# A change to a kernel

A Trainium2 kernel in raw Bass. Each change is traced through the code before it is run; then its result is given, and at the end why.

## The inputs

From the reference program:

~~~python
D_MODEL = 2048
BATCH = 1
SEQ = 256
DEPTH = 1
HEAD_DIM = 64
SWA_Q_HEADS = D_MODEL // (2 * HEAD_DIM)
SWA_KV_HEADS = max(1, SWA_Q_HEADS // 8)
SWA_GROUP = SWA_Q_HEADS // SWA_KV_HEADS
SWA_WINDOW = 128
SWA_BLOCK = 128
MOBA_HEADS = D_MODEL // (2 * HEAD_DIM)
MOBA_BLOCK = 256
MOBA_TOPK = 3
MOBA_Q_CHUNK = 32
N_HEADS = SWA_Q_HEADS + MOBA_HEADS
D_SWA = SWA_Q_HEADS * HEAD_DIM
D_SWA_KV = SWA_KV_HEADS * HEAD_DIM
D_MOBA = MOBA_HEADS * HEAD_DIM
D_MIX = D_SWA + D_MOBA
D_QKV = D_SWA + 2 * D_SWA_KV + 3 * D_MOBA
SPLIT_POINTS = [D_SWA, D_SWA + D_SWA_KV, D_SWA + 2 * D_SWA_KV,
                D_SWA + 2 * D_SWA_KV + D_MOBA, D_SWA + 2 * D_SWA_KV + 2 * D_MOBA]
REL_BUCKETS = 32
REL_MAX_DISTANCE = 2048
N_GROUPS = 4
EXPERTS_PER_GROUP = 8
N_EXPERTS = N_GROUPS * EXPERTS_PER_GROUP
D_EXPERT = 512
EXPERT_TOPK = 2
EPS = 1e-6
NEG = -1e30
SCALE = 1.0 / math.sqrt(HEAD_DIM)
kernel_name = 'hybrid_swa_sink_moba_hmoe_adaln'
_drawn_inputs = setup_inputs
def setup_inputs(seed: int = 0) -> dict:
    key = jax.random.key(seed)
    ks = jax.random.split(key, 20)
    def nrm(k, shape, scale):
        return jax.random.normal(k, shape, jnp.float32) * scale
    d = D_MODEL
    return {
        'x': nrm(ks[0], (BATCH, SEQ, d), 1.0),
        'c': nrm(ks[1], (BATCH, d), 1.0),
        'rel_bias': nrm(ks[2], (REL_BUCKETS, N_HEADS), 0.5),
        'w_ada': nrm(ks[3], (DEPTH, d, 6 * d), 0.5 * d ** -0.5),
        'b_ada': nrm(ks[4], (DEPTH, 6 * d), 0.1),
        'norm1_g': 1.0 + nrm(ks[5], (DEPTH, d), 0.02),
        'norm2_g': 1.0 + nrm(ks[6], (DEPTH, d), 0.02),
        'w_qkv': nrm(ks[7], (DEPTH, d, D_QKV), d ** -0.5),
        'attn_sinks': nrm(ks[8], (DEPTH, SWA_Q_HEADS), 0.5),
        'swa_out_g': 1.0 + nrm(ks[9], (DEPTH, D_SWA), 0.02),
        'moba_out_g': 1.0 + nrm(ks[10], (DEPTH, D_MOBA), 0.02),
        'w_o': nrm(ks[11], (DEPTH, D_MIX, d), D_MIX ** -0.5),
        'w_group': nrm(ks[12], (DEPTH, d, N_GROUPS), d ** -0.5),
        'b_group': nrm(ks[13], (DEPTH, N_GROUPS), 0.01),
        'w_expert_router': nrm(ks[14], (DEPTH, d, N_EXPERTS), d ** -0.5),
        'b_expert_router': nrm(ks[15], (DEPTH, N_EXPERTS), 0.01),
        'w_gate': nrm(ks[16], (DEPTH, N_EXPERTS, d, D_EXPERT), d ** -0.5),
        'w_up': nrm(ks[17], (DEPTH, N_EXPERTS, d, D_EXPERT), d ** -0.5),
        'w_down': nrm(ks[18], (DEPTH, N_EXPERTS, D_EXPERT, d), D_EXPERT ** -0.5),
        'final_g': 1.0 + nrm(ks[19], (d,), 0.02),
    }
def setup_inputs(seed=0):
    import zlib
    import numpy as np
    out = dict(_drawn_inputs(seed))
    spreads = {}
    factors = {'norm1_g': 6.597,
     'norm2_g': 4.979,
     'attn_sinks': 8.0,
     'swa_out_g': 8.0,
     'moba_out_g': 8.0,
     'b_group': 8.0,
     'b_expert_router': 27.238,
     'final_g': 8.372}
    for name, (base, spread) in spreads.items():
        noise = np.random.default_rng([zlib.crc32(name.encode()), seed]).standard_normal(out[name].shape)
        drawn = base * np.exp(spread * noise) if base else spread * noise
        out[name] = __import__('jax').numpy.asarray(drawn.astype(out[name].dtype))
    for name, factor in factors.items():
        out[name] = (out[name] * factor).astype(out[name].dtype)
    return out
~~~

## The kernel

This version passes the check below. Parts that the changes do not touch are left out, as marked.

~~~python
import math
from contextlib import ExitStack
import numpy as np
import concourse.bass as bass
from concourse import mybir
F32 = mybir.dt.float32
I32 = mybir.dt.int32
ALU = mybir.AluOpType
ACT = mybir.ActivationFunctionType
AX = mybir.AxisListType
P = 128
D = 2048
T = 256
H = T // P
KT = D // P
# ... lines 16 to 22 left out
G, EPG = 4, 8
E = G * EPG
FE = 512
NR = G + E
SLOTS = 64
# ... lines 28 to 30 left out
SCALE = 1.0 / math.sqrt(HD)
RING = 8
SLOT = 4096
CW = 256
# ... lines 35 to 38 left out
UL = 384
EXP_CHUNKS = 6
# ... lines 41 to 47 left out
GROUP = ([(0, k) for k in range(4)] + [(1, k) for k in range(4)] + [(0, 4), (0, 5)] + [(2, k) for k in range(4)]
         + [(1, 4), (1, 5)] + [(3, k) for k in range(4)] + [(2, 4), (2, 5), (3, 4), (3, 5)])
GU_AT = [GROUP.index((i, 0)) for i in range(4)]
DN_AT = [GROUP.index((i, 4)) for i in range(4)]
GU_END = [k + 4 for k in GU_AT]
DN_END = [k + 2 for k in DN_AT]
C_ID, C_TRI, C_ONE = 0, P, 2 * P
C_IOTA = 3 * P
C_DG = C_IOTA + SLOTS
# ... lines 57 to 68 stand in the diff
    dist = 255 - np.arange(UL)
    line = np.zeros((BUCKETS, 2 * UL), np.float32)
    line[rel_bucket(dist), np.arange(UL)] = (dist >= 0)
# ... lines 72 to 76 left out
def stream_plan():
# ... lines 78 to 89 left out
    seen, free = {}, []
# ... lines 91 to 94 left out
def layer_kernel(nc, x, c, rel_bias, w_ada, b_ada, norm1_g, norm2_g, w_qkv, attn_sinks, swa_out_g,
# ... lines 96 to 99 left out
    PE0 = sum(who == "pe" for _, _, who in order)
    assert N0 % 2 == 0
    S0 = N0 % RING
    x_v = x[0].rearrange("(h p) n -> p h n", p=P)
# ... lines 104 to 107 left out
    gate_v = w_gate[0].rearrange("e (p t) n -> e p t n", t=KT)
    up_v = w_up[0].rearrange("e (p t) n -> e p t n", t=KT)
    down_v = w_down[0].rearrange("e (k p) n -> e p k n", p=P)
    u_scr = nc.dram_tensor("u_scr", [NH, UL], F32, kind="Internal").ap()
    m_scr = nc.dram_tensor("m_scr", [6, D], F32, kind="Internal").ap()
    with ExitStack() as ctx:
        def sb(name, n, dt=F32):
            return ctx.enter_context(nc.sbuf_tensor(name, [P, n], dt))
# ... lines 116 to 143 stand in the diff
        kTa = W[:, o:o + 2 * KVA * T].rearrange("p (b t) -> p b t", t=T)
        o += 2 * KVA * T
        L = W[:, o:o + 4 * 384].rearrange("p (b t) -> p b t", b=4)
# ... lines 147 to 153 left out
        g1b = W[:, 0:D]
        wr = W[:, o - 4 * T:o - 4 * T + KT * NR].rearrange("p (t n) -> p t n", n=NR)
        lgT = W[0:NR, o - 4 * T + KT * NR:o - 4 * T + KT * NR + T]
# ... lines 157 to 169 stand in the diff
        ones = cst[:, C_ONE:C_ONE + P]
        iota = cst[:, C_IOTA:C_IOTA + SLOTS]
# ... lines 172 to 178 stand in the diff
        g1T, goT, g2T = small(KT), small(KT), small(KT)
        g1goT = sm[:, at[0] - 3 * KT:at[0] - KT]
        A1, B1, A2, B2 = small(KT), small(KT), small(KT), small(KT)
        sink = small(NHA)
# ... lines 183 to 189 stand in the diff
        assert KT * NR + T + NR <= 4 * T
        rt_at = [RT0]
        def rt(*dims):
            n = int(np.prod(dims))
            v = W[:, rt_at[0]:rt_at[0] + n]
            rt_at[0] += n
            names = "abc"[:len(dims)]
            if len(dims) == 1:
                return v
            spec = "p (" + " ".join(names) + ") -> p " + " ".join(names)
            return v.rearrange(spec, **dict(zip(names, dims)))
# ... lines 201 to 209 stand in the diff
        pe_chunk = sem("pe_chunk")
        ab_ok = sem("ab_ok")
        brow_in = sem("brow_in")
        kz = sem("kz")
        u_ps, u_ok, u_out = sem("u_ps"), sem("u_ok"), sem("u_out")
        ss_ok, ms_ok, rt_ok, id_ok = sem("ss_ok"), sem("ms_ok"), sem("rt_ok"), sem("id_ok")
        tr_ps, tr_act, tr_dve = sem("tr_ps"), sem("tr_act"), sem("tr_dve")
        aff_act, aff_dve = sem("aff_act"), sem("aff_dve")
        silu_e, silu_c = sem("silu_e"), sem("silu_c")
        accd, mod_ps, mod_ok, mod_out, mod_in = sem("accd"), sem("mod_ps"), sem("mod_ok"), sem("mod_out"), sem("mod_in")
        qkv_ok = sem("qkv_ok")
        s_ps, lg_ok, nm_ok, p_ok, sum_ok = sem("s_ps"), sem("lg_ok"), sem("nm_ok"), sem("p_ok"), sem("sum_ok")
        pn_ok, pt_ps, pt_ok, y_ps, y_ok, sq_ok, yss_ps = (sem("pn_ok"), sem("pt_ps"), sem("pt_ok"), sem("y_ps"),
                                                          sem("y_ok"), sem("sq_ok"), sem("yss_ps"))
        yms_ok, yrt_ok, yn_ok = sem("yms_ok"), sem("yrt_ok"), sem("yn_ok")
        x1_ok, x1_ss, xr_ok = sem("x1_ok"), sem("x1_ss"), sem("xr_ok")
        rw_in = sem("rw_in")
        rl_ps, rl_ok, rt_ps, pos_ps, mem_ok, ge_in, ge_ok, e2_in, e2_ok = (
            sem("rl_ps"), sem("rl_ok"), sem("rt_ps"), sem("pos_ps"), sem("mem_ok"), sem("ge_in"),
            sem("ge_ok"), sem("e2_in"), sem("e2_ok"))
        routed = sem("routed")
        eq_ok, sel_ok = sem("eq_ok"), sem("sel_ok")
# ... lines 232 to 240 stand in the diff
        v_ch, a_ch = sem("v_ch"), sem("a_ch")
        def on_ring(eng, kind, i):
            n = number[kind, i]
            eng.wait_ge(landed[n % RING], 16 * (n // RING + 1))
# ... lines 245 to 247 left out
            def link(ins):
                n[0] += 1
                ins.then_inc(s, 1)
                eng.wait_ge(s, n[0])
# ... lines 252 to 262 left out
        def quadrant_rows(pt_):
            return bass.AP(b_ada.tensor, b_ada.offset + pt_ * D, [[512, 4], [0, 32], [1, 512]])
# ... lines 265 to 278 stand in the diff
            def load(n, dst, src):
                if n >= RING:
                    who, count = free_at[n - RING]
                    read_by(sp, who, count)
                sp.dma_start(dst, src).then_inc(landed[n % RING], 16)
            for n, (kind, i, _) in enumerate(order):
                s = slot(n % RING)
                if kind in ("ada", "adv"):
                    src = ada_v[:, 2 * i[1]:2 * i[1] + 2, i[0] * D:(i[0] + 1) * D]
# ... lines 288 to 290 left out
                elif kind == "bias":
                    if i == 0:
                        sp.wait_ge(u_out, 16)
                    src = bass.AP(u_scr.tensor, u_scr.offset + i * 16 * UL, [[1, P], [UL, 16], [1, T]])
# ... lines 295 to 299 left out
            def expert_chunk(e, k, s):
                if k < 4:
                    v = (gate_v, up_v)[k % 2]
                    t0 = (k // 2) * (KT // 2)
                    return (slot(s).rearrange("p (t n) -> p t n", n=FE), v[e, :, t0:t0 + KT // 2, :])
                return (slot(s).rearrange("p (t n) -> p t n", n=D), down_v[e, :, 2 * (k - 4):2 * (k - 4) + 2, :])
            for m in range(EXP_CHUNKS * E):
                if m < RING:
                    read_by(sp, *free_at[N0 + m - RING])
                else:
                    sp.wait_ge(pe_chunk, PE0 + m - RING + 1)
# ... lines 311 to 330 stand in the diff
                sp.dma_start(out_v[:, h, n0:n0 + D // 2], acc[:, h, n0:n0 + D // 2]).then_inc(o_out, 16)
            sp.wait_ge(o_out, 16 * 2 * H)
        @block.gpsimd
        def _(pool):
            pool.dma_start(line, line_d).then_inc(line_in, 16)
            pool.dma_start(relb, rel_bias).then_inc(line_in, 16)
# ... lines 337 to 342 stand in the diff
            for i, pt_ in enumerate(MADE[2:]):
                pool.wait_ge(mod_ok, i + 2 if i else 1)
# ... lines 345 to 350 stand in the diff
                    pool.dma_start(rb[:, G:NR], bass.AP(b_router.tensor, b_router.offset, [[0, P], [1, E]])).then_inc(rw_in, 16)
                pool.dma_start(brow, quadrant_rows(pt_)).then_inc(brow_in, 16)
                pool.wait_ge(mod_ok, i + 3)
                rows = bass.AP(mrow.tensor, mrow.offset, [[mrow.ap[0][0] * 32, 4], [1, 512]])
                pool.dma_start(m_scr[pt_].rearrange("(q n) -> q n", q=4), rows).then_inc(mod_out, 16)
                pool.wait_ge(mod_out, 16 * (i + 1))
# ... lines 357 to 367 stand in the diff
            act.wait_ge(c_in, 16)
            A.activation(cE, cT, ACT.Exp, scale=-1.0).then_inc(silu_e, 1)
            act.wait_ge(x_in, 16)
# ... lines 371 to 377 stand in the diff
                act.wait_ge(tr_ps, i + 1)
                A.activation(hT[:, 2 * i:2 * i + 2, :], PS[:, i % 4, :].rearrange("p (k t) -> p k t", k=2),
                             ACT.Copy).then_inc(tr_act, 1)
# ... lines 381 to 383 left out
            for t in range(0, KT, 2):
                A.activation(hT[:, t, :], hT[:, t, :], ACT.Identity, scale=A1[:, t:t + 1],
                             bias=B1[:, t:t + 1]).then_inc(aff_act, 1)
            for cc in range(QKV_CHUNKS):
                act.wait_ge(pe_chunk, 2 * ADA_CHUNKS + cc + 1)
                ps = PS[:, cc % 4, :]
                ps2 = ps.rearrange("p (b t) -> p b t", b=2)
                if cc < NQ or BQ <= cc < BK:
                    b0 = cc * CPB if cc < NQ else NHA // 2 + (cc - BQ) * CPB
                    back = bass.AP(ps.tensor, ps.offset + P - 1, [list(ps.ap[0]), [P, 2 * CPB], [-1, P]])
                    A.activation(qT[:, b0:b0 + CPB, :].rearrange("p b (h t) -> p (b h) t", h=H), back, ACT.Copy,
                                 scale=SCALE).then_inc(qkv_ok, 1)
# ... lines 396 to 402 left out
                elif cc < BV:
                    b0 = (cc - BK) * CPB
                    for r in range(2):
                        dst = kTb[64 * r:64 * r + 64, 2 * b0 + r:2 * b0 + r + 3:2, :]
# ... lines 407 to 411 left out
            def exps(h):
                act.wait_ge(nm_ok, h + 1)
                A.activation(L[:, h % 4, 0:T], L[:, h % 4, 0:T], ACT.Exp, bias=nmx[:, h, 0:1],
                             accum_out=psum_[:, h, 0:1])
                last = A.activation(L[:, h % 4, T:384], L[:, h % 4, T:384], ACT.Exp, bias=nmx[:, h, 1:2],
                                    accum_out=psum_[:, h, 1:2])
# ... lines 418 to 425 left out
            def squares(b):
# ... lines 427 to 429 left out
                A.activation(sq[:, b % 2 * T:(b % 2 + 1) * T], yT[:, b, :], ACT.Square).then_inc(sq_ok, 1)
# ... lines 431 to 438 left out
                    squares((h - 5) // 2)
            act.wait_ge(yms_ok, 1)
# ... lines 441 to 447 stand in the diff
                    last = A.activation(sq[:, h * CW:(h + 1) * CW], x1[:, h, cc * CW:(cc + 1) * CW],
                                        ACT.Square, accum_out=part[:, h, cc:cc + 1])
# ... lines 450 to 453 left out
            A.activation(rstd, rstd, ACT.Sqrt).then_inc(rt_ok, 1)
            act.wait_ge(ab_ok, 2)
            for i in range(0, KT // 2, 2):
                act.wait_ge(tr_ps, KT // 2 + i + 1)
                for r in range(2):
                    t = 2 * i + r
                    last = A.activation(h2T[:, t, :], PS[:, i % 4, r * T:(r + 1) * T], ACT.Identity,
                                        scale=A2[:, t:t + 1], bias=B2[:, t:t + 1])
                last.then_inc(tr_act, 1)
            act.wait_ge(rl_ps, 1)
            A.activation(lgT, PS[0:NR, 4, 0:T], ACT.Copy).then_inc(rl_ok, 1)
            act.wait_ge(ge_in, 1)
# ... lines 466 to 515 stand in the diff
                A.activation(rstd[:, h:h + 1], rstd[:, h:h + 1], ACT.Sqrt).then_inc(f_r, 1)
        @block.vector
        def _(dve):
# ... lines 519 to 527 left out
            V.tensor_tensor(u_sb, PS[0:NH, 7, 0:UL], line[:, UL:2 * UL], ALU.add).then_inc(u_ok, 1)
            dve.wait_ge(ss_ok, H)
            V.tensor_scalar(rstd, ssum, 1.0 / D, EPS, ALU.mult, ALU.add).then_inc(ms_ok, 1)
# ... lines 531 to 684 left out
            by_group(R_mem, R_t8).then_inc(mem_ok, 1)
# ... lines 686 to 695 left out
            link(V.tensor_tensor(R_o1, R_o1, R_o2, ALU.add))
            link(by_group(gates, R_o1))
            dve.wait_ge(pos_ps, 1)
# ... lines 699 to 719 stand in the diff
                for k in range(2 * 4):
                    h, ch = k // 4, k % 4
                    dve.wait_ge(sc_ps, 8 * p + k + 1)
                    a = acc[:, h, 512 * ch:512 * ch + 512]
# ... lines 724 to 796 stand in the diff
                link(V.reduce_sum(ssum[:, h:h + 1], part[:, h, 0:4], axis=AX.X))
                V.tensor_scalar(rstd[:, h:h + 1], ssum[:, h:h + 1], 1.0 / D, EPS, ALU.mult, ALU.add).then_inc(f_rt, 1)
                dve.wait_ge(f_r, h + 1)
                link(V.reciprocal(rstd[:, h:h + 1], rstd[:, h:h + 1]))
                for n0 in (0, D // 2):
                    a = acc[:, h, n0:n0 + D // 2]
                    V.scalar_tensor_tensor(a, a, rstd[:, h:h + 1], fgb[:, n0:n0 + D // 2], ALU.mult, ALU.mult).then_inc(o_ok, 1)
        @block.tensor
        def _(pe):
            mm = nc.tensor.matmul
            pe.wait_ge(line_in, 32)
            mm(PS[0:NH, 7, 0:UL], relb, line[:, 0:UL], start=True, stop=True).then_inc(u_ps, 1)
            def transposes(rows, done_act, done_dve):
                for i in range(KT // 2):
                    if i >= 4:
                        pe.wait_ge(tr_act, done_act(i - 4))
                        if done_dve(i - 4):
                            pe.wait_ge(tr_dve, done_dve(i - 4))
                    for r in range(2):
                        for h in range(H):
                            last = mm(PS[:, i % 4, r * T + h * P:r * T + (h + 1) * P],
                                      rows(h, 2 * i + r), idr[:, h * P:(h + 1) * P],
                                      start=True, stop=True)
                    last.then_inc(tr_ps, 1)
            pe.wait_ge(vrow_in, 48)
            pe.wait_ge(cst_in, 16)
# ... lines 823 to 829 stand in the diff
                    pe.wait_ge(landed[j], 16 * i + 16)
                    w = slot(j).rearrange("p (t n) -> p t n", t=2)
# ... lines 832 to 835 left out
                    last.then_inc(pe_chunk, 1)
# ... lines 837 to 913 left out
            for cc in range(WO_CHUNKS):
# ... lines 915 to 923 left out
                last.then_inc(pe_chunk, 1)
# ... lines 925 to 931 left out
            last.then_inc(rl_ps, 1)
            sum_part(3)
            pe.wait_ge(rl_ok, 1)
            for h in range(H):
# ... lines 936 to 947 stand in the diff
                return s
            def scatter(p):
                pe.wait_ge(selT_ok, p + 1)
                pe.wait_ge(yd_ok, 4 * p + 4)
                for k in range(8):
                    h, ch = k // 4, k % 4
                    pe.wait_ge(acc_ok, 8 * p + max(1, k))
                    mm(PS[:, 6 + k % 2, :], selT[:, h * P:(h + 1) * P], yd[:, 512 * ch:512 * ch + 512],
                       start=True, stop=True).then_inc(sc_ps, 1)
            def sel_transpose(p, pi):
# ... lines 958 to 976 stand in the diff
                        w = ring[:, s * SLOT:(s + 2) * SLOT].rearrange("p (m t n) -> p m t n", m=2, n=FE)
                        for t in range(KT // 2):
# ... lines 979 to 985 stand in the diff
                    pe.wait_ge(hid_ok, 4 * g + i + 1)
                    for b in range(2):
                        last = nc.tensor.transpose(PS[:, 3, b * P:(b + 1) * P], hid[:, b * P:(b + 1) * P], ident)
                    last.then_inc(hd_ps, 1)
                def down(i):
# ... lines 991 to 993 left out
                    for j in range(2):
                        w = slot(chunk_at(g, DN_AT[i] + j)).rearrange("p (b n) -> p b n", b=2)
                        for b in range(2):
                            for i2 in range(2):
                                for q in range(2):
                                    ch = 2 * i2 + q
                                    last = mm(PS[64 * q:64 * q + 64, 4 + i2, :], hidT[:, b, 64 * j:64 * j + 64],
# ... lines 1001 to 1006 stand in the diff
                down(0)
# ... lines 1008 to 1014 left out
                down(2)
# ... lines 1016 to 1055 stand in the diff
def kernel(**inputs):
    import numpy as _np
# ... lines 1058 to 1073 left out
~~~

## The check

Each version is built for the chip and then run in the instruction-level simulator with its race detector on. The run must end, and the outputs must be finite and agree with the reference within bounds. A version can fail by a data race, a semaphore race, a deadlock, NaN or inf, wrong values, a read of memory that it has not written, or a refusal by the build. The simulator fills memory that was never written with NaN and refuses most reads of bytes that still belong to an earlier tile.

## Change 1, to the kernel above

~~~diff
--- before.py
+++ after.py
@@ -57,12 +57,15 @@
 C_DE = C_DG + G
 C_REV = C_DE + EPG
 C_N = C_REV + P
+PAIRS = 2 * T
+ROUNDS = T // SLOTS
 def constants():
-    c = np.zeros((P, C_N), np.float32)
+    c = np.zeros((P, C_N + PAIRS), np.float32)
     c[:, C_ID:C_ID + P] = np.eye(P)
     c[:, C_TRI:C_TRI + P] = np.triu(np.ones((P, P)), 1)
     c[:, C_ONE:C_ONE + P] = 1.0
     c[:, C_IOTA:C_IOTA + SLOTS] = np.arange(SLOTS)
+    c[:, C_N:C_N + PAIRS] = np.arange(PAIRS)
     c[:, C_DG:C_DG + G] = np.arange(G, 0, -1)
     c[:, C_DE:C_DE + EPG] = np.arange(EPG, 0, -1)
     c[:, C_REV:C_REV + P] = np.eye(P)[::-1]
@@ -116,28 +119,30 @@
         def sem(name):
             return ctx.enter_context(nc.semaphore(name))
         ring = sb("ring", RING * SLOT)
-        r1 = sb("r1", H * D)
-        r2 = sb("r2", H * D)
+        r12 = sb("r12", 2 * H * D + SLOTS)
+        r1, r2 = r12[:, 0:H * D], r12[:, H * D:2 * H * D]
         r3 = sb("r3", H * D)
         W = sb("W", 7424)
         cst = sb("cst", C_N)
         vrow = sb("vrow", P)
-        gy = sb("gy", H * CW)
+        gysq = sb("gysq", H * CW + 2 * T)
+        gy, sq = gysq[:, 0:H * CW], gysq[:, H * CW:H * CW + 2 * T]
         idr = sb("idr", H * P)
-        sq = sb("sq", 2 * T)
-        sm = sb("sm", 640)
+        sm = sb("sm", 576)
         ovi = sb("ovi", 1, I32)
+        base_i = sb("base_i", ROUNDS * E, I32)
         PS = ctx.enter_context(nc.psum_tensor("PS", [P, 8, 512], F32))
         def slot(s):
             return ring[:, s * SLOT:(s + 1) * SLOT]
-        x1 = r1[:, :].rearrange("p (h n) -> p h n", h=H)
-        qT = r1[:, :].rearrange("p (b t) -> p b t", t=T)
-        hT = r2[:, :].rearrange("p (k t) -> p k t", t=T)
+        x0 = r1.rearrange("p (h n) -> p h n", h=H)
+        qT = r1.rearrange("p (b t) -> p b t", t=T)
+        hT = r2.rearrange("p (k t) -> p k t", t=T)
         yT = hT
         kTb = r3[:, :].rearrange("p (b t) -> p b t", t=T)
-        h2T = kTb
-        acc = r3[:, :].rearrange("p (h n) -> p h n", h=H)
-        fgb = r2[:, 0:D]
+        h2T = qT
+        x1 = r3[:, :].rearrange("p (h n) -> p h n", h=H)
+        acc = x1
+        hTc = r12[:, 0:KT * PAIRS].rearrange("p (k n) -> p k n", n=PAIRS)
         VW = (KVA + NHB) * HD
         v_sb = W[:, 0:H * VW].rearrange("p (h n) -> p h n", h=H)
         o = H * VW
@@ -157,13 +162,16 @@
         RT0 = o
         yd = W[:, 0:D]
         EQ = W[:, 2048:2560].rearrange("p (h n) -> p h n", h=H)
-        selr = W[:, 2560:3072].rearrange("p (h n) -> p h n", h=H)
-        selg = W[:, 3072:3584].rearrange("p (h n) -> p h n", h=H)
-        selT = W[:, 3584:3840]
-        ex, den, rc, sg, hid = [W[:, 3840 + T * i:3840 + T * (i + 1)] for i in range(5)]
+        selg = W[:, 3584:4096].rearrange("p (h n) -> p h n", h=H)
+        selT = W[:, 4096:4352]
+        ex, hid = [W[:, 4352 + T * i:4352 + T * (i + 1)] for i in range(2)]
         hidT = W[:, 5120:5376].rearrange("p (b n) -> p b n", b=2)
         g2b = W[:, 5376:5376 + D]
         junk = W[:, 0:D]
+        hE = [v.rearrange("p (k n) -> p k n", n=SLOTS) for v in (gysq[:, :], W[:, 2560:3584])]
+        iota_pairs = W[:, 6400:6400 + PAIRS]
+        selc = W[:, 0:2 * PAIRS].rearrange("p (h n) -> p h n", h=H)
+        cntT = W[0:E, 2 * PAIRS:2 * PAIRS + P]
         ident = cst[:, C_ID:C_ID + P]
         rev = cst[:, C_REV:C_REV + P]
         tri = cst[:, C_TRI:C_TRI + P]
@@ -172,7 +180,7 @@
         at = [0]
         def small(n):
             at[0] += n
-            assert at[0] <= 640
+            assert at[0] <= 576
             return sm[:, at[0] - n:at[0]]
         ssum, rstd = small(H), small(H)
         cT, cE = small(KT), small(KT)
@@ -183,7 +191,6 @@
         nmx, psum_, rden = (small(NH * 2).rearrange("p (h t) -> p h t", t=2) for _ in range(3))
         esink = small(NHA * 2).rearrange("p (h t) -> p h t", t=2)
         part = small(H * WO_CHUNKS).rearrange("p (h c) -> p h c", h=H)
-        over = small(H * E).rearrange("p (h e) -> p h e", h=H)
         posx, gatex = (small(H * (E + 4)).rearrange("p (h e) -> p h e", h=H) for _ in range(2))
         posm, gates = posx[:, :, 0:E], gatex[:, :, 0:E]
         rb = W[:, RT0 - 4 * T + KT * NR + T:RT0 - 4 * T + KT * NR + T + NR]
@@ -201,9 +208,10 @@
         R_lg, R_goh, R_t4, R_ge, R_x = rt(H, NR), rt(H, G), rt(H, G), rt(H, G), rt(H, G, EPG)
         R_in, R_in2, R_o1, R_o2, R_t8 = (rt(H, EPG) for _ in range(5))
         R_gm, R_v1, R_v2, R_m, R_e2, R_w1 = (rt(H) for _ in range(6))
-        R_mem = rt(H, E)
-        F_h = slot(6).rearrange("p (k t) -> p k t", t=T)
-        F_ex, F_hid, F_hT, F_y = (slot(7)[:, i * FE:(i + 1) * FE] for i in range(4))
+        R_mem, R_dst = rt(H, E), rt(H, E)
+        R_d1, R_d2 = rt(H), rt(H)
+        FG = (S0 + EXP_CHUNKS * E - RING) % RING
+        fgb, sqr = slot(FG)[:, 0:D], r12[:, 0:512]
         x_in, cst_in, small_in, line_in = sem("x_in"), sem("cst_in"), sem("small_in"), sem("line_in")
         c_in, brow1_in, vrow_in, vec_ps, mc_ps, mc_ok = (sem(n) for n in ("c_in", "brow1_in", "vrow_in", "vec_ps", "mc_ps", "mc_ok"))
         landed = [sem(f"landed{s}") for s in range(RING)]
@@ -232,9 +240,9 @@
         ga_ps, hg_act, hg_dve = sem("ga_ps"), sem("hg_act"), sem("hg_dve")
         ex_ok, silu_st, hid_ok, hd_ps, hidT_ok = sem("ex_ok"), sem("silu_st"), sem("hid_ok"), sem("hd_ps"), sem("hidT_ok")
         st_ps, selT_ok, yd_ok, sc_ps, acc_ok = sem("st_ps"), sem("selT_ok"), sem("yd_ok"), sem("sc_ps"), sem("acc_ok")
-        fb_in, fb_up, fb_ex, fb_hid, fb_tps, fb_tok, fb_dn, fb_acc, fb_ht, fb_hps, fb_link = (
-            [sem(f"fb{i}") for i in range(11)])
-        fb_y = sem("fb_y")
+        cnt_ps, cnt_ok, base_ps, base_ok, gat_ok, win_ok, pairs_in, pad_ok, shift_ok = (
+            sem("cnt_ps"), sem("cnt_ok"), sem("base_ps"), sem("base_ok"), sem("gat_ok"), sem("win_ok"),
+            sem("pairs_in"), sem("pad_ok"), sem("shift_ok"))
         fg_in = sem("fg_in")
         fin_in, f_ss, f_ms, f_rt, f_r, o_ok, o_out = (sem("fin_in"), sem("f_ss"), sem("f_ms"), sem("f_rt"),
                                                     sem("f_r"), sem("o_ok"), sem("o_out"))
@@ -265,14 +273,14 @@
         @block.sync
         def _(sp):
             sp.dma_start(cT, c[0].rearrange("(p t) -> p t", t=KT)).then_inc(c_in, 16)
-            sp.dma_start(cst[:, :], cst_d).then_inc(cst_in, 16)
+            sp.dma_start(cst[:, :], cst_d[:, 0:C_N]).then_inc(cst_in, 16)
             for pt_, dst in ((SH1, brow), (SC1, sq[:, :])):
                 sp.dma_start(dst, quadrant_rows(pt_)).then_inc(brow1_in, 16)
             sp.dma_start(vrow[0:KT, :], norm1_g[0].rearrange("(t p) -> t p", p=P)).then_inc(vrow_in, 16)
             for i, v in enumerate((swa_out_g, moba_out_g)):
                 sp.dma_start(vrow[KT + i * KT // 2:KT + (i + 1) * KT // 2, :],
                              v[0].rearrange("(t p) -> t p", p=P)).then_inc(vrow_in, 16)
-            sp.dma_start(x1, x_v).then_inc(x_in, 16)
+            sp.dma_start(x0, x_v).then_inc(x_in, 16)
             def read_by(sp, who, count):
                 s, each = {"pe": (pe_chunk, 1), "dve": (accd, 2), "bias": (lg_ok, NH // 2), "x": (xr_ok, 1)}[who]
                 sp.wait_ge(s, each * count)
@@ -311,20 +319,23 @@
                 i, k = GROUP[m % 24]
                 dst, src = expert_chunk(4 * (m // 24) + i, k, (S0 + m) % RING)
                 sp.dma_start(dst, src).then_inc(landed[(S0 + m) % RING], 16)
-            sp.wait_ge(pe_chunk, PE0 + EXP_CHUNKS * E)
+            def final_gain():
+                sp.dma_start(fgb, bass.AP(final_g.tensor, final_g.offset, [[0, P], [1, D]])).then_inc(fg_in, 16)
+            sp.wait_ge(pe_chunk, PE0 + EXP_CHUNKS * E - RING + 1)
+            final_gain()
             sp.wait_ge(routed, 1)
             n_over = sp.value_load(ovi[0:1, 0:1], min_val=0, max_val=1)
             with sp.If(n_over > 0):
-                with sp.Fori(0, E) as e:
-                    sp.wait_ge(fb_dn, 8 * e + 1)
-                    for k in range(4):
-                        v = (gate_v, up_v)[k % 2]
-                        t0 = (k // 2) * (KT // 2)
-                        sp.dma_start(slot(k).rearrange("p (t n) -> p t n", n=FE),
-                                     v[e, :, t0:t0 + KT // 2, :]).then_inc(fb_in, 16)
-                    for k in range(2):
-                        sp.dma_start(slot(4 + k).rearrange("p (t n) -> p t n", n=D),
-                                     down_v[e, :, 2 * k:2 * k + 2, :]).then_inc(fb_in, 16)
+                sp.wait_ge(fg_in, 16)
+                with sp.Fori(1, ROUNDS) as r:
+                    with sp.Fori(0, E // 4) as g:
+                        for m in range(24):
+                            sp.wait_ge(pe_chunk, PE0 + EXP_CHUNKS * E * r + 24 * g + m - RING + 1)
+                            i, k = GROUP[m]
+                            dst, src = expert_chunk(bass.ds(4 * g + i, 1), k, (S0 + m) % RING)
+                            sp.dma_start(dst, src).then_inc(landed[(S0 + m) % RING], 16)
+                sp.wait_ge(pe_chunk, PE0 + ROUNDS * EXP_CHUNKS * E)
+                final_gain()
             for k in range(2 * H):
                 h, n0 = k // 2, k % 2 * (D // 2)
                 sp.wait_ge(o_ok, k + 1)
@@ -337,6 +348,7 @@
             pool.dma_start(g2T, norm2_g[0].rearrange("(p t) -> p t", t=KT)).then_inc(small_in, 16)
             pool.dma_start(sink, bass.AP(attn_sinks.tensor, attn_sinks.offset, [[0, P], [1, NHA]])).then_inc(small_in, 16)
             nc.gpsimd.memset(r3[:, :], 0.0).then_inc(kz, 1)
+            nc.gpsimd.memset(r12[:, KT * PAIRS:KT * PAIRS + SLOTS], 0.0).then_inc(pad_ok, 1)
             nc.gpsimd.memset(W[:, H * VW:H * VW + 2 * KVA * T], 0.0).then_inc(kz, 1)
             pool.wait_ge(u_ok, 1)
             pool.dma_start(u_scr, u_sb).then_inc(u_out, 16)
@@ -345,6 +357,7 @@
                 if pt_ == G2:
                     pool.wait_ge(y_ok, NH // 2)
                     pool.dma_start(g1b, bass.AP(m_scr.tensor, m_scr.offset + G1 * D, [[0, P], [1, D]])).then_inc(mod_in, 16)
+                    pool.dma_start(iota_pairs, cst_d[:, C_N:C_N + PAIRS]).then_inc(pairs_in, 16)
                     pool.dma_start(wr[:, :, 0:G], w_group[0].rearrange("(p t) n -> p t n", t=KT)).then_inc(rw_in, 16)
                     pool.dma_start(wr[:, :, G:NR], w_router[0].rearrange("(p t) n -> p t n", t=KT)).then_inc(rw_in, 16)
                     pool.dma_start(rb[:, 0:G], bass.AP(b_group.tensor, b_group.offset, [[0, P], [1, G]])).then_inc(rw_in, 16)
@@ -357,11 +370,26 @@
                 if pt_ not in (G1, G2):
                     dst = {SH2: B2, SC2: A2}[pt_]
                     pool.dma_start(dst, m_scr[pt_].rearrange("(p t) -> p t", t=KT)).then_inc(mod_in, 16)
-            pool.wait_ge(rl_ps, 1)
-            nc.gpsimd.tensor_copy(r3[:, :], r1[:, :]).then_inc(acc_ok, 1)
+            pool.wait_ge(gat_ok, H)
             pool.dma_start(g2b, bass.AP(m_scr.tensor, m_scr.offset + G2 * D, [[0, P], [1, D]])).then_inc(fin_in, 16)
-            pool.wait_ge(pe_chunk, PE0 + 24 * (E // 4 - 1) + GU_END[3])
-            pool.dma_start(fgb, bass.AP(final_g.tensor, final_g.offset, [[0, P], [1, D]])).then_inc(fg_in, 16)
+            def windows(r, g):
+                for i in range(4):
+                    first = pool.value_load(base_i[0:1, bass.ds(E * r + 4 * g + i, 1)], min_val=0, max_val=PAIRS)
+                    free = GU_END[i - 2] if i > 1 else GU_END[i + 2] - 24
+                    pool.wait_ge(pe_chunk, PE0 + EXP_CHUNKS * E * r + 24 * g + free)
+                    span = bass.AP(hTc.tensor, hTc.offset + first, [list(hTc.ap[0]), [PAIRS, KT], [1, SLOTS]])
+                    nc.gpsimd.tensor_copy(hE[i % 2], span).then_inc(win_ok, 1)
+            pool.wait_ge(pad_ok, 1)
+            pool.wait_ge(base_ok, ROUNDS)
+            pool.wait_ge(hg_act, KT // 2)
+            pool.wait_ge(hg_dve, KT // 2)
+            with pool.Fori(0, E // 4) as g:
+                windows(0, g)
+            n_over = pool.value_load(ovi[0:1, 0:1], min_val=0, max_val=1)
+            with pool.If(n_over > 0):
+                with pool.Fori(1, ROUNDS) as r:
+                    with pool.Fori(0, E // 4) as g:
+                        windows(r, g)
         @block.scalar
         def _(act):
             A = nc.scalar
@@ -371,7 +399,7 @@
             for h in range(H):
                 if h:
                     act.wait_ge(ss_ok, h)
-                A.activation(junk, x1[:, h, :], ACT.Square, accum_out=ssum[:, h:h + 1]).then_inc(ss_ok, 1)
+                A.activation(junk, x0[:, h, :], ACT.Square, accum_out=ssum[:, h:h + 1]).then_inc(ss_ok, 1)
             act.wait_ge(ms_ok, 1)
             A.activation(rstd, rstd, ACT.Sqrt).then_inc(rt_ok, 1)
             for i in range(0, KT // 2, 2):
@@ -441,7 +469,7 @@
             A.activation(sq[:, :], sq[:, :], ACT.Sqrt).then_inc(yrt_ok, 1)
             act.wait_ge(s_ps, NH)
             xs = on_ring(act, "x", 0)
-            A.activation(r1[:, :], xs, ACT.Copy).then_inc(xr_ok, 1)
+            A.activation(r3[:, :], xs, ACT.Copy).then_inc(xr_ok, 1)
             for cc in range(WO_CHUNKS):
                 act.wait_ge(x1_ok, cc + 1)
                 for h in range(H):
@@ -466,50 +494,47 @@
             A.activation(R_ge, R_ge, ACT.Exp).then_inc(ge_ok, 1)
             act.wait_ge(e2_in, 1)
             A.activation(R_e2, R_e2, ACT.Exp).then_inc(e2_ok, 1)
-            def hg_evac(g):
-                for i in range(0, KT // 2, 2):
-                    act.wait_ge(ga_ps, 8 * g + i + 1)
-                    for t in (2 * i, 2 * i + 1):
-                        last = A.activation(hT[:, t, :], PS[:, 2, t % 2 * T:(t % 2 + 1) * T], ACT.Identity,
-                                            scale=A2[:, t:t + 1], bias=B2[:, t:t + 1])
-                    last.then_inc(hg_act, 1)
+            act.wait_ge(cnt_ps, 1)
+            A.activation(cntT, PS[0:E, 6, 0:P], ACT.Copy).then_inc(cnt_ok, 1)
+            for t in range(0, KT, 2):
+                act.wait_ge(ga_ps, t + 1)
+                A.activation(hTc[:, t, :], PS[:, t % 4, :], ACT.Identity, scale=A2[:, t:t + 1],
+                             bias=B2[:, t:t + 1]).then_inc(hg_act, 1)
             def selT_evac(p):
                 act.wait_ge(st_ps, p + 1)
                 A.activation(selT, PS[:, 2, 0:T], ACT.Copy).then_inc(selT_ok, 1)
-            with act.Fori(0, E // 4) as g:
-                hg_evac(g)
+            def expert_group(q):
                 def exp_gate(i):
-                    act.wait_ge(pe_chunk, PE0 + 24 * g + GU_END[i])
+                    act.wait_ge(pe_chunk, PE0 + 24 * q + GU_END[i])
                     if i:
-                        act.wait_ge(hid_ok, 4 * g + i)
+                        act.wait_ge(hid_ok, 4 * q + i)
                     A.activation(ex, PS[:, i % 2, 0:T], ACT.Exp, scale=-1.0).then_inc(ex_ok, 1)
                 def hidT_evac(i):
-                    act.wait_ge(hd_ps, 4 * g + i + 1)
+                    act.wait_ge(hd_ps, 4 * q + i + 1)
                     A.activation(hidT, PS[:, 3, 0:T].rearrange("p (b n) -> p b n", b=2), ACT.Copy).then_inc(hidT_ok, 1)
                 exp_gate(0)
-                selT_evac(2 * g)
+                selT_evac(2 * q)
                 exp_gate(1)
                 hidT_evac(0)
                 exp_gate(2)
                 hidT_evac(1)
                 exp_gate(3)
                 hidT_evac(2)
-                selT_evac(2 * g + 1)
+                selT_evac(2 * q + 1)
                 hidT_evac(3)
+            with act.Fori(0, E // 4) as g:
+                expert_group(g)
             act.wait_ge(routed, 1)
             n_over = act.value_load(ovi[0:1, 0:1], min_val=0, max_val=1)
             with act.If(n_over > 0):
-                with act.Fori(0, E) as e:
-                    for h in range(H):
-                        act.wait_ge(fb_up, 2 * e + h + 1)
-                        A.activation(F_ex, PS[:, 0, :], ACT.Exp, scale=-1.0).then_inc(fb_ex, 1)
-                        act.wait_ge(fb_tps, 2 * e + h + 1)
-                        A.activation(F_hT, PS[:, 2, :], ACT.Copy).then_inc(fb_tok, 1)
-                act.wait_ge(fb_acc, 8 * E)
+                with act.Fori(1, ROUNDS) as r:
+                    with act.Fori(0, E // 4) as g:
+                        expert_group(E // 4 * r + g)
+                act.wait_ge(acc_ok, 4 * E * ROUNDS + 1)
             for h in range(H):
                 for ch in range(4):
                     act.wait_ge(acc_ok, 8 * (E // 2 - 1) + 4 * h + ch + 2)
-                    A.activation(F_ex, acc[:, h, 512 * ch:512 * ch + 512], ACT.Square,
+                    A.activation(sqr, acc[:, h, 512 * ch:512 * ch + 512], ACT.Square,
                                  accum_out=part[:, h, ch:ch + 1]).then_inc(f_ms, 1)
                     act.wait_ge(f_ms, 4 * h + ch + 1)
                 act.wait_ge(f_rt, h + 1)
@@ -699,21 +724,35 @@
             link(V.scalar_tensor_tensor(posm, PS[:, 7, 0:H * E].rearrange("p (h e) -> p h e", h=H), 1.0, R_mem,
                                         ALU.add, ALU.mult))
             link(V.tensor_scalar(posm, posm, -1.0, None, ALU.add))
-            link(V.scalar_tensor_tensor(over, posm, float(SLOTS), gates, ALU.is_ge, ALU.mult))
             link(V.reduce_max(R_m[:, 0:1], PS[:, 7, H * E:(H + 1) * E], axis=AX.X))
             link(V.tensor_scalar(R_m[:, 1:2], R_m[:, 0:1], float(SLOTS), None, ALU.is_gt))
             V.tensor_copy(ovi[:, :], R_m[:, 1:2]).then_inc(routed, 1)
+            dve.sem_inc(acc_ok, 1)
+            dve.wait_ge(base_ps, 1)
+            first = PS[:, 5, 0:E]
+            link(V.tensor_tensor(R_dst, posm, first.unsqueeze(1).to_broadcast([P, H, E]), ALU.add))
+            link(V.tensor_tensor(R_dst, R_dst, R_mem, ALU.mult))
+            link(V.reduce_max(R_d1, R_dst, axis=AX.X))
+            link(V.reduce_sum(R_d2, R_dst, axis=AX.X))
+            link(V.tensor_tensor(R_d2, R_d2, R_d1, ALU.subtract))
+            dve.wait_ge(pairs_in, 16)
+            for h in range(H):
+                link(V.tensor_scalar(selc[:, h], iota_pairs, R_d1[:, h:h + 1], None, ALU.is_equal))
+                link(V.scalar_tensor_tensor(selc[:, h], iota_pairs, R_d2[:, h:h + 1], selc[:, h], ALU.is_equal, ALU.max))
+                V.tensor_scalar(selc[:, h], selc[:, h], rstd[:, h:h + 1], None, ALU.mult).then_inc(gat_ok, 1)
+            for r in range(ROUNDS):
+                V.tensor_scalar(base_i[:, E * r:E * (r + 1)], first, float(SLOTS * r), float(PAIRS), ALU.add,
+                                ALU.min).then_inc(base_ok, 1)
             dve.wait_ge(routed, 1)
-            def build_sel(g):
+            def build_sel(g, n):
                 shape = [P, 4, SLOTS]
                 for h in range(H):
                     pos4 = posx[:, h, bass.ds(4 * g, 4)].unsqueeze(2).to_broadcast(shape)
                     V.tensor_tensor(EQ[:, h].rearrange("p (e s) -> p e s", e=4), pos4,
                                     iota.unsqueeze(1).to_broadcast(shape), ALU.is_equal).then_inc(eq_ok, 1)
-                dve.wait_ge(eq_ok, 2 * g + 2)
+                dve.wait_ge(eq_ok, 2 * n + 2)
                 for h in range(H):
                     gt4 = gatex[:, h, bass.ds(4 * g, 4)].unsqueeze(2).to_broadcast(shape)
-                    V.tensor_scalar(selr[:, h], EQ[:, h], rstd[:, h:h + 1], None, ALU.mult).then_inc(sel_ok, 1)
                     V.tensor_tensor(selg[:, h].rearrange("p (e s) -> p e s", e=4),
                                     EQ[:, h].rearrange("p (e s) -> p e s", e=4), gt4, ALU.mult).then_inc(sel_ok, 1)
             def acc_add(p):
@@ -724,73 +763,53 @@
                     V.tensor_tensor(a, a, PS[:, 6 + k % 2, :], ALU.add).then_inc(acc_ok, 1)
             def silu_up(g, i):
                 dve.wait_ge(ex_ok, 4 * g + i + 1)
-                V.tensor_scalar_add(den, ex, 1.0).then_inc(silu_st, 1)
+                V.tensor_scalar_add(ex, ex, 1.0).then_inc(silu_st, 1)
                 dve.wait_ge(silu_st, 12 * g + 3 * i + 1)
-                V.reciprocal(rc, den).then_inc(silu_st, 1)
+                V.reciprocal(ex, ex).then_inc(silu_st, 1)
                 dve.wait_ge(silu_st, 12 * g + 3 * i + 2)
-                V.tensor_tensor(sg, rc, PS[:, i % 2, 0:T], ALU.mult).then_inc(silu_st, 1)
+                V.tensor_tensor(ex, ex, PS[:, i % 2, 0:T], ALU.mult).then_inc(silu_st, 1)
                 dve.wait_ge(silu_st, 12 * g + 3 * i + 3)
                 if i:
                     dve.wait_ge(hd_ps, 4 * g + i)
-                V.tensor_tensor(hid, sg, PS[:, i % 2, T:2 * T], ALU.mult).then_inc(hid_ok, 1)
+                V.tensor_tensor(hid, ex, PS[:, i % 2, T:2 * T], ALU.mult).then_inc(hid_ok, 1)
             def result(g, i):
                 dve.wait_ge(pe_chunk, PE0 + 24 * g + DN_END[i])
-                if i == 0:
-                    dve.wait_ge(fin_in, 16)
                 ydv = yd.rearrange("p (i q n) -> p i q n", i=2, q=2)
                 g2v = g2b.rearrange("p (i q n) -> p i q n", i=2, q=2)
                 for q in range(2):
                     rows = slice(64 * q, 64 * q + 64)
                     V.tensor_tensor(ydv[64 * (i % 2):64 * (i % 2) + 64, :, q, :], PS[rows, 4:6, :],
                                     g2v[rows, :, q, :], ALU.mult).then_inc(yd_ok, 1)
-            build_sel(0)
+            build_sel(0, 0)
+            for t in range(1, KT, 2):
+                dve.wait_ge(ga_ps, t + 1)
+                V.tensor_scalar(hTc[:, t, :], PS[:, t % 4, :], A2[:, t:t + 1], B2[:, t:t + 1], ALU.mult,
+                                ALU.add).then_inc(hg_dve, 1)
+            dve.wait_ge(fin_in, 16)
+            def expert_group(g, q, n):
+                silu_up(q, 0)
+                silu_up(q, 1)
+                result(q, 0)
+                silu_up(q, 2)
+                result(q, 1)
+                acc_add(2 * q)
+                silu_up(q, 3)
+                result(q, 2)
+                dve.wait_ge(st_ps, 2 * q + 2)
+                build_sel(g + 1, n + 1)
+                result(q, 3)
+                acc_add(2 * q + 1)
             with dve.Fori(0, E // 4) as g:
-                for i in range(1, KT // 2, 2):
-                    dve.wait_ge(ga_ps, 8 * g + i + 1)
-                    for t in (2 * i, 2 * i + 1):
-                        last = V.tensor_scalar(hT[:, t, :], PS[:, 3, t % 2 * T:(t % 2 + 1) * T], A2[:, t:t + 1],
-                                               B2[:, t:t + 1], ALU.mult, ALU.add)
-                    last.then_inc(hg_dve, 1)
-                silu_up(g, 0)
-                silu_up(g, 1)
-                result(g, 0)
-                silu_up(g, 2)
-                result(g, 1)
-                acc_add(2 * g)
-                silu_up(g, 3)
-                result(g, 2)
-                dve.wait_ge(st_ps, 2 * g + 2)
-                build_sel(g + 1)
-                result(g, 3)
-                acc_add(2 * g + 1)
+                expert_group(g, g, g)
             n_over = dve.value_load(ovi[0:1, 0:1], min_val=0, max_val=1)
             with dve.If(n_over > 0):
-                for i in range(KT // 2):
-                    dve.wait_ge(fb_hps, i + 1)
-                    for r in range(2):
-                        t = 2 * i + r
-                        V.tensor_scalar(F_h[:, t, :], PS[:, 3 + i % 2, r * T:(r + 1) * T], A2[:, t:t + 1],
-                                        B2[:, t:t + 1], ALU.mult, ALU.add).then_inc(fb_ht, 1)
-                with dve.Fori(0, E) as e:
-                    for h in range(H):
-                        dve.wait_ge(fb_ex, 2 * e + h + 1)
-                        V.tensor_scalar_add(F_ex, F_ex, 1.0).then_inc(fb_link, 1)
-                        dve.wait_ge(fb_link, 6 * e + 3 * h + 1)
-                        V.reciprocal(F_ex, F_ex).then_inc(fb_link, 1)
-                        dve.wait_ge(fb_link, 6 * e + 3 * h + 2)
-                        V.tensor_tensor(F_ex, F_ex, PS[:, 0, :], ALU.mult).then_inc(fb_link, 1)
-                        dve.wait_ge(fb_link, 6 * e + 3 * h + 3)
-                        V.tensor_tensor(F_hid, F_ex, PS[:, 1, :], ALU.mult).then_inc(fb_hid, 1)
-                        for ch in range(4):
-                            dve.wait_ge(fb_dn, 8 * e + 4 * h + ch + 2)
-                            a = acc[:, h, 512 * ch:512 * ch + 512]
-                            V.tensor_tensor(F_y, PS[:, 3 + ch, :], g2b[:, 512 * ch:512 * ch + 512],
-                                            ALU.mult).then_inc(fb_y, 1)
-                            dve.wait_ge(fb_y, 8 * e + 4 * h + ch + 1)
-                            V.scalar_tensor_tensor(a, F_y, over[:, h, bass.ds(e, 1)], a,
-                                                   ALU.mult, ALU.add).then_inc(fb_acc, 1)
-                            dve.wait_ge(fb_acc, 8 * e + 4 * h + ch + 1)
-                dve.wait_ge(fb_acc, 8 * E)
+                with dve.Fori(1, ROUNDS) as r:
+                    V.tensor_scalar(posx, posx, -float(SLOTS), None, ALU.add).then_inc(shift_ok, 1)
+                    dve.wait_ge(shift_ok, r)
+                    build_sel(0, (E // 4 + 1) * r)
+                    with dve.Fori(0, E // 4) as g:
+                        expert_group(g, E // 4 * r + g, (E // 4 + 1) * r + g)
+                dve.wait_ge(fg_in, 32)
             dve.wait_ge(fg_in, 16)
             for h in range(H):
                 dve.wait_ge(f_ms, 4 * h + 4)
@@ -823,7 +842,7 @@
             mm(PS[:, 5, 0:2 * KT], vrow[0:2 * KT, :], ident[0:2 * KT, 0:2 * KT], start=True, stop=True).then_inc(vec_ps, 1)
             pe.wait_ge(id_ok, H)
             pe.wait_ge(x_in, 16)
-            transposes(lambda h, t: x1[:, h, t * P:(t + 1) * P], lambda i: (i + 2) // 2, lambda i: (i + 1) // 2)
+            transposes(lambda h, t: x0[:, h, t * P:(t + 1) * P], lambda i: (i + 2) // 2, lambda i: (i + 1) // 2)
             pe.wait_ge(silu_c, 1)
             with pe.Fori(0, 2) as i:
                 for j in range(ADA_CHUNKS):
@@ -936,12 +955,24 @@
                 last = mm(PS[:, 5, h * NR:(h + 1) * NR], lgT[:, h * P:(h + 1) * P], ident[0:NR, 0:NR], start=True, stop=True)
             last.then_inc(rt_ps, 1)
             pe.wait_ge(mem_ok, 1)
+            mm(PS[0:E, 6, 0:P], R_mem[:, 0], ones, start=True, stop=False)
+            mm(PS[0:E, 6, 0:P], R_mem[:, 1], ones, start=False, stop=True).then_inc(cnt_ps, 1)
             mm(PS[:, 7, 0:E], tri, R_mem[:, 0], start=True, stop=True)
             mm(PS[:, 7, E:2 * E], tri, R_mem[:, 1], start=True, stop=False)
             mm(PS[:, 7, E:2 * E], ones, R_mem[:, 0], start=False, stop=True)
             mm(PS[:, 7, 2 * E:3 * E], ones, R_mem[:, 0], start=True, stop=False)
             mm(PS[:, 7, 2 * E:3 * E], ones, R_mem[:, 1], start=False, stop=True).then_inc(pos_ps, 1)
-            pe.wait_ge(routed, 1)
+            pe.wait_ge(cnt_ok, 1)
+            mm(PS[:, 5, 0:E], cntT, tri[0:E, 0:E], start=True, stop=True).then_inc(base_ps, 1)
+            pe.wait_ge(gat_ok, H)
+            for t in range(KT):
+                if t >= 4:
+                    pe.wait_ge((hg_act, hg_dve)[t % 2], t // 2 - 1)
+                for h in range(H):
+                    last = mm(PS[:, t % 4, :], x1[:, h, t::KT], selc[:, h], start=(h == 0), stop=(h == H - 1))
+                last.then_inc(ga_ps, 1)
+            pe.wait_ge(hg_act, KT // 2)
+            pe.wait_ge(hg_dve, KT // 2)
             def chunk_at(g, m):
                 s = (S0 + m) % RING
                 pe.wait_ge(landed[s], 16 * (N0 // RING + 1 + (S0 + m) // RING) + 48 * g)
@@ -958,19 +989,9 @@
                 for h in range(H):
                     last = nc.tensor.transpose(PS[:, 2, h * P:(h + 1) * P], selg[:, h, pi * P:(pi + 1) * P], ident)
                 last.then_inc(st_ps, 1)
-            with pe.Fori(0, E // 4) as g:
-                pe.wait_ge(sel_ok, 4 * g + 4)
-                for i in range(KT // 2):
-                    if i >= 2:
-                        pe.wait_ge((hg_act, hg_dve)[i % 2], 4 * g + i // 2)
-                    for r in range(2):
-                        for h in range(H):
-                            last = mm(PS[:, 2 + i % 2, r * T:(r + 1) * T], x1[:, h, 2 * i + r::KT], selr[:, h],
-                                      start=(h == 0), stop=(h == H - 1))
-                    last.then_inc(ga_ps, 1)
-                pe.wait_ge(hg_act, 4 * g + 4)
-                pe.wait_ge(hg_dve, 4 * g + 4)
+            def expert_group(g, n):
                 def gate_up(i):
+                    pe.wait_ge(win_ok, 4 * g + i + 1)
                     for half in range(2):
                         s = chunk_at(g, GU_AT[i] + 2 * half)
                         chunk_at(g, GU_AT[i] + 2 * half + 1)
@@ -979,7 +1000,7 @@
                             k = half * (KT // 2) + t
                             for j in range(2):
                                 last = mm(PS[64 * j:64 * j + 64, i % 2, :].rearrange("p (m n) -> p m n", m=2),
-                                          hT[:, k, i * SLOTS:(i + 1) * SLOTS], w[:, :, t, 256 * j:256 * j + 256],
+                                          hE[i % 2][:, k], w[:, :, t, 256 * j:256 * j + 256],
                                           start=(k == 0), stop=(k == KT - 1))
                         last.then_inc(pe_chunk, 2)
                 def hid_transpose(i):
@@ -1001,6 +1022,7 @@
                                               w[:, b, 512 * ch:512 * ch + 512], start=(j + b == 0), stop=(j + b == 2))
                         last.then_inc(pe_chunk, 1)
                 gate_up(0)
+                pe.wait_ge(sel_ok, 2 * n + 2)
                 sel_transpose(2 * g, 0)
                 gate_up(1)
                 hid_transpose(0)
@@ -1016,40 +1038,14 @@
                 hid_transpose(3)
                 down(3)
                 scatter(2 * g + 1)
+            with pe.Fori(0, E // 4) as g:
+                expert_group(g, g)
+            pe.wait_ge(routed, 1)
             n_over = pe.value_load(ovi[0:1, 0:1], min_val=0, max_val=1)
             with pe.If(n_over > 0):
-                pe.wait_ge(acc_ok, 8 * E // 2 + 1)
-                for i in range(KT // 2):
-                    if i >= 2:
-                        pe.wait_ge(fb_ht, 2 * (i - 1))
-                    for r in range(2):
-                        for h in range(H):
-                            last = mm(PS[:, 3 + i % 2, r * T + h * P:r * T + (h + 1) * P], x1[:, h, 2 * i + r::KT],
-                                      idr[:, h * P:(h + 1) * P], start=True, stop=True)
-                    last.then_inc(fb_hps, 1)
-                pe.wait_ge(fb_ht, KT)
-                pe.sem_inc(fb_dn, 1)
-                with pe.Fori(0, E) as e:
-                    pe.wait_ge(fb_in, 96 * e + 96)
-                    for h in range(H):
-                        for m in range(2):
-                            for t in range(KT):
-                                w = slot(2 * (t // 8) + m).rearrange("p (t n) -> p t n", n=FE)
-                                last = mm(PS[:, m, :], F_h[:, t, h * P:(h + 1) * P], w[:, t % 8, :],
-                                          start=(t == 0), stop=(t == KT - 1))
-                        last.then_inc(fb_up, 1)
-                        pe.wait_ge(fb_hid, 2 * e + h + 1)
-                        for k in range(4):
-                            last = nc.tensor.transpose(PS[:, 2, k * P:(k + 1) * P], F_hid[:, k * P:(k + 1) * P], ident)
-                        last.then_inc(fb_tps, 1)
-                        pe.wait_ge(fb_tok, 2 * e + h + 1)
-                        for ch in range(4):
-                            for k in range(4):
-                                w = slot(4 + k // 2).rearrange("p (b n) -> p b n", b=2)
-                                last = mm(PS[:, 3 + ch, :], F_hT[:, k * P:(k + 1) * P],
-                                          w[:, k % 2, 512 * ch:512 * ch + 512], start=(k == 0), stop=(k == 3))
-                            last.then_inc(fb_dn, 1)
-                        pe.wait_ge(fb_acc, 8 * e + 4 * h + 4)
+                with pe.Fori(1, ROUNDS) as r:
+                    with pe.Fori(0, E // 4) as g:
+                        expert_group(E // 4 * r + g, (E // 4 + 1) * r + g)
 _INS = ['x', 'c', 'rel_bias', 'w_ada', 'b_ada', 'norm1_g', 'norm2_g', 'w_qkv', 'attn_sinks', 'swa_out_g',
         'moba_out_g', 'w_o', 'w_group', 'b_group', 'w_expert_router', 'b_expert_router', 'w_gate', 'w_up',
         'w_down', 'final_g']
~~~

### Trace

1. Hunks in order.
   - Constants: 512 extra columns in the DRAM constant only.
   - Buffers: `r12` (8256) holds `r1`, `r2` and a 64-column pad; `gysq` joins `gy` and `sq`; `sm` is 576; `base_i` is new; `x1`=`acc`=`r3`, `h2T`=`qT`, `hTc` spans `r12`.
   - W views: `selg`, `selT`, `ex`, `hid` move; `hE[1]`, `iota_pairs`, `selc`, `cntT` are new.
   - Small tiles: `over` goes; `R_dst`, `R_d1`, `R_d2` come; `fgb` sits in ring slot FG.
   - Semaphores: the fb set goes; cnt, base, gat, win, pairs, pad and shift come.
   - SP: repeat rounds reload all experts. Pool: windows into `hE`. ACT: `cntT` and half of `hTc`. DVE: pair indices, `selc`, `base_i`, the rest of `hTc`. PE: counts, bases, one gather, rounds.

2. Space. Float counts: ring 32768, r12 8256, r3 4096, W 7424, cst 588, vrow 128, gysq 1024, idr 256, sm 576, ovi 1, base_i 128. The sum is 55245 words, 220980 bytes. The old sum is 220468 bytes. Both are below 229376 (224 KiB) and above 208 KiB, so the passing build does not enforce the latter on these tiles. Growth is 512 bytes. `sm` shrinks by 64 and `over` was 2*32=64, so the assert holds.

3. Does `x1` in `r3` overwrite live keys? ACT writes `r3` after `act.wait_ge(s_ps, NH)`, when all score matmuls reading `kTb` and `qT` are done. `h2T` then reuses `qT`. The acc copy is gone, but acc starts as x1 itself. The gather reads x1 on PE before any scatter, and `acc_add` waits `sc_ps`, so it is not disturbed.

4. Counts. `R_mem[:, h]` (K=128, M=32) times ones (N=128) gives expert counts in bank 6. ACT copies them to W[0:32, 1024:1152] after `cnt_ps`; `selc` is 0:1024, so they do not overlap. `tri` is strictly upper, so bank 5 gets the exclusive prefix on every partition. Bank 5's logits were read by DVE before `mem_ok`. DVE reads `first` until the `base_i` writes, and PE reuses bank 5 only in `down`, after `hid_ok`, which is later on DVE.

5. Pair index. `R_dst=(posm+first)*R_mem` is 0 for non-members. With two members, max gives one and sum minus max the other; a destination of 0 leaves d2=0, which is right. The top-2 construction of `R_mem` is left out. `link` waits between the steps. The total is 512 pairs, the width of `iota_pairs`.

6. Could `g2b` (W 5376:7424) land on live routing data or on `iota_pairs` (6400:6912)? Pool waits `gat_ok, H`, the last `selc` instruction, after which DVE reads neither. The `iota_pairs` load follows `y_ok` at NH//2. Its placement against RT0 depends on left-out constants in `o`; the printed lines give no conflict.

7. Gather. t=4 needs `hg_act`>=1 (bank 0), t=5 `hg_dve`>=1 (bank 1), t=15 `hg_dve`>=6, which is t=11 evacuated from bank 3. PE then waits 8 and 8. ACT waits `ga_ps` t+1 and DVE likewise. `hTc` overwrites `h2T` and `yT`, whose PE reads precede the gather in PE order. Matmuls complete in program order per the Trainium skill's TensorE page.

8. Windows. Base is at most 512; the farthest element is 15*512+512+63=8255, inside 8256. The pad is memset under `pad_ok`; elsewhere a long window reads another pair's finite data, and `selT` has zeros there. `hE` holds 16*64=1024. Reuse: GU_END=[4,8,14,20]. i=0 waits -10 (previous gate 2), i=1 waits -4 (previous gate 3), i=2 waits 4, i=3 waits 8. Each frees the right half. Of `pe_chunk`, window 0 needs only PE0-10, so PE's first `win_ok` wait cannot lock on that count. PSUM is not touched by GpSimd here, as that engine requires. `gysq` last served ACT and DVE before the `hg_act` and `hg_dve` that Pool waits on.

9. Selection. Round 0 makes builds 0..8, two `sel_ok` each; PE waits 2n+2. Round r starts at n=9r, matching `(E // 4 + 1) * r`. `eq_ok` follows 2n+2. `shift_ok` reaches r in round r. Positions become pos-64r; non-members stay negative. The window uses base+64r, so slot s names the same pair. `selg` rewriting waits `st_ps` 2q+2.

10. SiLU in place. Each step waits `silu_st` 12q+3i+1..3. ACT rewrites `ex` for i>0 after `hid_ok`; for i=0 of the next group `pe_chunk` at +4 follows PE's wait for `hid_ok` 4q+4. With the old group gather gone, is bank 2 safe? `scatter(2g+1)` waits `selT_ok`, so ACT has finished before the next transpose. Banks 0 and 1 are released by `hid_ok` through `hid_transpose`.

11. `dve.sem_inc(acc_ok, 1)` is a sequencer increment and can precede the `ovi` copy's end, but readers of `ovi` wait `routed`. Bank 7 position and count reads were linked. Base totals: 1+512=513, matching `4 * E * ROUNDS + 1`.

12. Streaming. FG=S0, holding chunk 184. The wait is PE0+185; gate increments are 2, so 186 is first, after chunks 184 and 185. In the repeat, m=0 waits PE0+185 and `fg_in` 16 orders the overwrite. Landed counts grow 48 per group with g=8r+g. The last reload waits PE0+768; DVE waits `fg_in` 32. `sqr` overwrites `hTc` only after acc_ok 122 or 513, past every window.

13. `expert_chunk(bass.ds(4 * g + i, 1), ...)` gives the source a leading dimension of 1, [1,128,8,512], against [128,8,512]. The element order and count agree; the old loop indexed with plain `e`. Whether the builder insists on equal rank, the Trainium skill does not say.

14. Weighing. No printed line shows a race, deadlock or wrong number. The riskiest new access is the register-offset window over `hTc`, closed by the `min` with PAIRS, the pad, and the `hg_act`/`hg_dve` waits. What stays open is a build refusal over the rank in step 13 or the 512 extra bytes. The forecast is a pass.

Verdict before the run: it passes the check (chance of passing: 72 in 100).

### Result

The version passed the check. It also gave the right result on a Trainium2 chip.

## Why change 1 passed

A near version failed with a data race:

~~~text
PsumBankConflict: PSUM bank conflict (core 0): DVE READ(PS) and the earlier PE WRITE(PS) both use PSUM bank 7, partitions 0-31, and nothing orders them: the earlier instruction is PE instruction #1332 and engine DVE is only synchronized with PE instructions through #1331.
Prior Instruction I-4528 :  PE Matmult wait:S[cnt_ok]>=1 out=[dt.float32@PS_set+3680:[[4096, 128], [1, 32]]] in=[dt.float32@cst_set+128:[[588, 32], [1, 32]], dt.float32@W_set+1024:[[7424, 32], [1, 128]]] start_tensor_calc=True stop_tensor_calc=True tile_size=(32, 128) tile_position=(0, 0)  update:S[base_ps]++1
[cut]
~~~

From that version to this one:

~~~diff
--- before.py
+++ after.py
@@ -730,5 +730,5 @@
             dve.sem_inc(acc_ok, 1)
             dve.wait_ge(base_ps, 1)
-            first = PS[:, 7, 3 * E:4 * E]
+            first = PS[:, 5, 0:E]
             link(V.tensor_tensor(R_dst, posm, first.unsqueeze(1).to_broadcast([P, H, E]), ALU.add))
             link(V.tensor_tensor(R_dst, R_dst, R_mem, ALU.mult))
@@ -964,5 +964,5 @@
             mm(PS[:, 7, 2 * E:3 * E], ones, R_mem[:, 1], start=False, stop=True).then_inc(pos_ps, 1)
             pe.wait_ge(cnt_ok, 1)
-            mm(PS[:, 7, 3 * E:4 * E], cntT, tri[0:E, 0:E], start=True, stop=True).then_inc(base_ps, 1)
+            mm(PS[:, 5, 0:E], cntT, tri[0:E, 0:E], start=True, stop=True).then_inc(base_ps, 1)
             pe.wait_ge(gat_ok, H)
             for t in range(KT):
~~~

The placement of the new base matmul is the easiest place to break. On PE it follows the `pos_ps` matmuls and waits only `cnt_ok`, an ACT increment, so nothing holds it behind DVE's reads of bank 7: `PS[:, 7, 0:H * E]` for `posm` and `PS[:, 7, H * E:(H + 1) * E]` for `R_m`.

The near version wrote `PS[:, 7, 3 * E:4 * E]`. 7*512+96=3680 is the `PS_set+3680` of the message, and that Matmult waits `cnt_ok`. DVE is synchronized only through #1331, likely the `pos_ps` matmul, and the write is #1332. The message does not name the DVE instruction; likely it is the `posm` read. The columns are disjoint, but the PSUM skill page's rule is per bank and quadrant, and the message reports the same kind of conflict. By that page the near version would risk a collision on a chip; not run.

Here the output is `PS[:, 5, 0:E]`. PE's `pe.wait_ge(mem_ok, 1)` stands after the logits in bank 5, whose DVE reads are in left-out lines. DVE reads `first` only after `base_ps`, and PE next writes bank 5 in `down`, behind `hid_ok`, which DVE posts after its `base_i` instructions.

The trace in hindsight. Step 4 decided the case: it follows bank 5 from the logits to `down`. Step 11 adds that the bank 7 reads are linked, but neither step says why bank 7 would have raced.

Step 11 is false in "readers of `ovi` wait `routed`". Pool's `value_load(ovi...)` has no such wait; `pool.wait_ge(base_ok, ROUNDS)` covers it, since those four increments come from DVE instructions later than the `ovi` copy.

Recounted and sound: 220980 bytes, 8255 inside 8256, 513, and PE0+185.

Steps 4 (logit reads), 5 (`R_mem`), 6 (`o`) and 8 (last use of `gysq`) rest on left-out lines. The result settles the rank doubt of step 13 and the space doubt of step 2: the build accepted both.

To carry over. When a new matmul output is put in unused columns of a PSUM bank, check that PE waits for every other engine's reads of that bank and quadrant that do not themselves wait for the new matmul; a wait on a third engine's semaphore does not cover them unless that engine had itself waited for those reads.
